# A change to a kernel

A Trainium2 kernel in raw Bass. Each change is traced through the code before it is run; then its result is given, and at the end why.

## The inputs

From the reference program:

~~~python
D_MODEL = 1024
BATCH = 1
SEQ = 256
DEPTH = 1
N_META = 16
D_SSM = D_MODEL // 2
SSM_GROUP = 16
N_SSM_GROUPS = D_SSM // SSM_GROUP
SSM_STATE = 64
D_CONV = D_MODEL // 2
CONV_WIDTH = 31
N_EXPERTS = 32
TOP_K = 4
D_EXPERT = D_MODEL
SWIGLU_LIMIT = 7.0
SWIGLU_ALPHA = 1.702
RMS_EPS = 1e-6
LN_EPS = 1e-5
DT_MIN = 1e-3
DT_MAX = 1e-1
D_IN_PROJ = D_SSM + 2 * D_CONV + 2 * D_MODEL
kernel_name = "hybrid_s5_conformer_moe_block"
~~~

The reference program's inputs, by name, type and shape:

~~~text
x: float32 [1, 256, 1024]
meta_tokens: float32 [16, 1024]
norm_mix_g: float32 [1, 1024]
w_in: float32 [1, 1024, 3584]
ssm_a_re: float32 [1, 32, 64]
ssm_a_im: float32 [1, 32, 64]
ssm_log_dt: float32 [1, 32]
ssm_b_re: float32 [1, 32, 64, 16]
ssm_b_im: float32 [1, 32, 64, 16]
ssm_c_re: float32 [1, 32, 16, 64]
ssm_c_im: float32 [1, 32, 16, 64]
ssm_d: float32 [1, 512]
w_s5_lin: float32 [1, 512, 1024]
w_s5_gate: float32 [1, 512, 1024]
conv_dw_w: float32 [1, 31, 1, 512]
conv_dw_b: float32 [1, 512]
conv_ln_g: float32 [1, 512]
conv_ln_b: float32 [1, 512]
w_conv_out: float32 [1, 512, 1024]
w_out: float32 [1, 1024, 1024]
norm_ffn_g: float32 [1, 1024]
router_w: float32 [1, 1024, 32]
router_b: float32 [1, 32]
w_gate_up: float32 [1, 32, 1024, 2048]
b_gate_up: float32 [1, 32, 2048]
w_down: float32 [1, 32, 1024, 1024]
b_down: float32 [1, 32, 1024]
norm_final_g: float32 [1024]
~~~

## The kernel

This version passes the check below. Parts that the changes do not touch are left out, as marked.

~~~python
from contextlib import ExitStack
import numpy as np
import concourse.bass as bass
from concourse import mybir
F32 = mybir.dt.float32
BF16 = mybir.dt.bfloat16
I32 = mybir.dt.int32
ALU = mybir.AluOpType
ACT = mybir.ActivationFunctionType
AX_X = mybir.AxisListType.X
P = 128
D = 1024
KT = D // P
S = 256
ST = S // P
META = 16
L = S + META
DS = D // 2
MT = DS // P
PM = MT - 1
NB = 16
QB = NB // MT
TAPS = 31
HALO = TAPS - 1 - META
EXP = 32
TOPK = 4
BS = 64
NBLK = EXP + (S * TOPK) // BS - 1
NBC = NBLK + 1
PAIR = 2
NPAIR = KT // PAIR
AHEAD = 2
TURNS = 5
EPS_RMS, EPS_LN = 1e-6, 1e-5
LIMIT, ALPHA = 7.0, 1.702
SLOT = 2048
NSLOT = 12
MSLOT = 7
NCK = L // 2
MC = META // 2
SC = S // 2
NPH = 26
SH = 4
TG = (TAPS + SH - 1) // SH
CW = HALO + L + 2
XW = S + SH * (TG - 1)
MAGIC = 1.5 * 2.0 ** 23
TWO_PI = (6.28125, 0.0019350051879882812, 3.0199159819567e-07)
LN2 = (0.693359375, -2.12194440e-4)
BIG = 9999.0
def build(nc, T, out):
    with ExitStack() as ctx:
        def sb(name, shape, dt=F32):
            return ctx.enter_context(nc.sbuf_tensor(name, shape, dt))
        def sem(name):
            return ctx.enter_context(nc.semaphore(name))
        Y_AT = NSLOT * SLOT
        G_AT = Y_AT + MT * S
        B_AT = G_AT + QB * L
        A_AT = B_AT + KT * L
# ... lines 61 to 65 left out
        early = sb("early", [P, 2048 + 2 * QB * L])
# ... lines 67 to 70 left out
        rW = sb("rW", [P, 1024])
        def view(r, at, *dims, rows=P, dt=F32):
            n = 1
            for d in dims:
# ... lines 75 to 130 left out
        h2 = view(rX, 0, ST, D)
# ... lines 132 to 138 left out
        hf = view(late, 0, ST, D)
# ... lines 140 to 143 left out
        hp = view(rC, 0, 3, ST, D, dt=BF16)
# ... lines 145 to 176 left out
        nbb = view(rC, 3072 + 512, P, rows=EXP)
        ident = sb("ident", [P, P])
        ones = sb("ones", [P, P])
        invc = sb("invc", [P, P])
# ... lines 181 to 206 left out
        ps = ctx.enter_context(nc.psum_tensor("ps", [P, 8, 512], F32))
# ... lines 208 to 217 left out
        h_tr, h_raw, gmix_in, gmix_tr = sem("h_tr"), sem("h_raw"), sem("gmix_in"), sem("gmix_tr")
        h_scaled, u_scaled, gmix_cols = sem("h_scaled"), sem("u_scaled"), sem("gmix_cols")
        par_tr, par_cols, disc_rows = sem("par_tr"), sem("par_cols"), sem("disc_rows")
        disc_tr, phases, sines, etab = sem("disc_tr"), sem("phases"), sem("sines"), sem("etab")
        bc_ready, bc_tr, bc_cols = sem("bc_ready"), sem("bc_tr"), sem("bc_cols")
        k_mm, drive_mm, drive_sb, drive_used = sem("k_mm"), sem("drive_mm"), sem("drive_sb"), sem("drive_used")
        kf_ready, states, y_mm, ya_ready = sem("kf_ready"), sem("states"), sem("y_mm"), sem("ya_ready")
        mm, mm_act, mm_dve, wo_used = sem("mm"), sem("mm_act"), sem("mm_dve"), sem("wo_used")
        glu, mean_mm, centred, squared, var_mm = (sem("glu"), sem("mean_mm"), sem("centred"), sem("squared"),
                                                  sem("var_mm"))
        var_ready, ln_root, ln_ready, conv_act = sem("var_ready"), sem("ln_root"), sem("ln_ready"), sem("conv_act")
        merge_ready, h2_ready, hf_ready = sem("merge_ready"), sem("h2_ready"), sem("hf_ready")
        h2T_act, h2T_dve, part1, rest1, part2, parts = (sem("h2T_act"), sem("h2T_dve"), sem("part1"), sem("rest1"),
                                                        sem("part2"), sem("parts"))
        logit_mm, top1, exps, masks, count_mm, pos_ready = (sem("logit_mm"), sem("top1"), sem("exps"), sem("masks"),
                                                            sem("count_mm"), sem("pos_ready"))
        plan_tr, plan_cols, plan_mm, plan_sel, plan = (sem("plan_tr"), sem("plan_cols"), sem("plan_mm"),
                                                       sem("plan_sel"), sem("plan"))
        onehot_ready, gather_mm, xT_ready = sem("onehot_ready"), sem("gather_mm"), sem("xT_ready")
        gu_done, dn_done, g1_ready, sg_ready, act_ready = (sem("gu_done"), sem("dn_done"), sem("g1_ready"),
                                                           sem("sg_ready"), sem("act_ready"))
        wsel_ready, act_tr, sel_tr, actT_ready, selT_ready = (sem("wsel_ready"), sem("act_tr"), sem("sel_tr"),
                                                              sem("actT_ready"), sem("selT_ready"))
        y_ready, scattered, blk_step, l1_ready = sem("y_ready"), sem("scattered"), sem("blk_step"), sem("l1_ready")
        stored, bq_zero, bgu_in, rw_in, bias_parts = (sem("stored"), sem("bq_zero"), sem("bgu_in"), sem("rw_in"),
# ... lines 243 to 262 left out
        N_IN, N_LOADS = len(in_cols), len(loads)
        PE_ORDER = []
# ... lines 265 to 269 left out
        def slot(n, dims):
            return view(ring, (n % MSLOT) * SLOT, *dims)
        USES = ["act"] * (2 * N_IN) + ["dve"] * (2 * KT)
        S5_USE, CO_USE = 2 * N_IN, 2 * N_IN + KT
        BANK = [4, 5, 6, 7, 0, 1]
        def bank(use):
            return BANK[(use - S5_USE) % 6]
        def emptied(eng, use):
            who = USES[use]
            eng.wait_ge(mm_act if who == "act" else mm_dve, USES[:use + 1].count(who))
        def used_up(eng, n):
            if n < N_IN:
                eng.wait_ge(mm, 2 * n + 2)
            elif n < N_IN + 4:
                eng.wait_ge(mm, S5_USE + 4 * ((n - N_IN) // 2 + 1))
            else:
                eng.wait_ge(mm, CO_USE + 4 * (n - N_IN - 3))
        gsl = [[view(ring, n * PAIR * SLOT, PAIR * SLOT) for n in range(NPAIR)] for odd in range(2)]
        gsl[1][0], gsl[1][1] = view(late, 0, PAIR * SLOT), view(early, 0, PAIR * SLOT)
        DN_AT, DN_ODD = KT * SLOT, KT * 1024
        dsl = [[view(ring, DN_AT + odd * DN_ODD + h * 4096, 4096) for h in range(2)] for odd in range(2)]
        def gu_rows(e, n):
            rows = T["w_gate_up"][0, e].rearrange("o (p k) n -> p (o k) n", k=KT)
            return rows[:, PAIR * n:PAIR * n + PAIR, :].rearrange("p k n -> p (k n)")
        def dn_rows(e, h):
            rows = T["w_down"][0, e].rearrange("o (h p j) n -> p (o h) (j n)", h=2, j=4)
            return rows[:, h, :]
        block = ctx.enter_context(nc.Block())
        @block.sync
        def _(sp):
            sp.dma_start(xin[0:P, 0, :], T["x"][0, 0:P, :]).then_inc(x_in[0], 16)
            sp.dma_start(xin[0:P, 1, :], T["x"][0, P:S, :]).then_inc(x_in[1], 16)
            def load(n):
                if n >= MSLOT:
                    used_up(sp, n - MSLOT)
                dims = (KT, 256) if n < N_IN else (MT, 512)
                sp.dma_start(slot(n, dims), loads[n]).then_inc(slot_in[n % MSLOT], 16)
            def whole(tail):
                sp.nop().then_inc(tail, 16)
            def first_gu(e, n):
                sp.dma_start(gsl[e][n], gu_rows(slice(e, e + 1), n)).then_inc(gu_in[e][n], 16)
            def first_dn(e, h):
                sp.dma_start(dsl[e][h], dn_rows(slice(e, e + 1), h)).then_inc(dn_in[e][h], 16)
            for n in range(2):
                load(n)
# ... lines 315 to 319 left out
            for name, at, n in (("ssm_d", 8, 4), ("conv_dw_b", 12, 4), ("conv_ln_g", 16, 4), ("conv_ln_b", 20, 4),
                                ("norm_ffn_g", 24, 8)):
                sp.dma_start(rows1[at:at + n, :], T[name].rearrange("o (m p) -> (o m) p", p=P)).then_inc(rows_in, 16)
            for n in range(2, 4):
                load(n)
# ... lines 325 to 338 left out
            sp.dma_start(taps, T["conv_dw_w"][0].rearrange("j o c -> (j o) c")[:, PM * P:].rearrange("j p -> p j"),
                         allow_slow_non_contiguous=True).then_inc(taps_in, 16)
            for n in range(N_IN, N_IN + 3):
                load(n)
            sp.wait_ge(drive_mm, MT)
            sp.dma_start(h2[:, 0, :], T["x"][0, 0:P, :]).then_inc(xres_in, 16)
            sp.dma_start(h2[:, 1, :], T["x"][0, P:S, :]).then_inc(xres_in, 16)
            for n in range(N_IN + 3, N_IN + 5):
                load(n)
            def load_wo(n):
                sp.dma_start(wo[n], wout[:, 2 * n:2 * n + 2, :]).then_inc(wo_in[n], 16)
# ... lines 350 to 362 left out
            for n in range(1, 4):
                load_wo(n)
            first_gu(0, 3)
            whole(gu_tail)
            used_up(sp, N_IN + 1)
            first_gu(0, 0)
            sp.wait_ge(ln_ready, 1)
            sp.dma_start(gffn, T["norm_ffn_g"][0:1, :].to_broadcast([P, D])).then_inc(late_in, 16)
            used_up(sp, N_IN + 3)
            first_gu(0, 1)
            used_up(sp, N_IN + 5)
            first_gu(0, 2)
            sp.wait_ge(wo_used, 2)
            first_dn(1, 0)
            sp.wait_ge(y_ready, 1)
            for h in range(2):
                sp.dma_start(ysb[64 * h:64 * h + EXP, :], T["b_down"][0, :, 512 * h:512 * h + 512]).then_inc(bdown_in, 16)
            sp.wait_ge(wo_mm, 2 * ST)
            first_dn(1, 1)
            whole(dn_tail)
            sp.wait_ge(parts, 2 * ST)
            first_gu(1, 0)
            sp.wait_ge(count_mm, 1)
            first_gu(1, 1)
            sp.wait_ge(plan, 1)
            def used_by(e):
                return sp.value_load(blk_last[0:1, bass.ds(e, 1)], min_val=0, max_val=NBLK - 1)
            def load_gu(e, odd, first, until, last):
                for n in range(first, until):
                    sp.wait_ge(gu_done, last * KT + PAIR * (n + 1))
                    sp.dma_start(gsl[odd][n], gu_rows(bass.ds(e, 1), n)).then_inc(gu_in[odd][n], 16)
                if until == NPAIR:
                    whole(gu_tail)
            def load_dn(e, odd, last):
                for h in range(2):
                    sp.wait_ge(dn_done, last * KT + 4 * (h + 1))
                    sp.dma_start(dsl[odd][h], dn_rows(bass.ds(e, 1), h)).then_inc(dn_in[odd][h], 16)
                whole(dn_tail)
            def load_last(last, before):
                e, odd = EXP - 1, (EXP - 1) % 2
                load_gu(e, odd, AHEAD, NPAIR - 1, last)
                sp.wait_ge(gu_done, last * KT + KT)
                rows = gu_rows(slice(e, e + 1), NPAIR - 1)
                sp.dma_start(gsl[odd][NPAIR - 1][:, 0:SLOT], rows[:, 0:SLOT]).then_inc(gu_in[odd][NPAIR - 1], 16)
                sp.dma_start(gsl[odd][NPAIR - 1][:, SLOT:], rows[:, SLOT:]).then_inc(gu_tail, 16)
                sp.wait_ge(dn_done, before * KT + 4)
                sp.dma_start(dsl[odd][0], dn_rows(slice(e, e + 1), 0)).then_inc(dn_in[odd][0], 16)
                sp.wait_ge(dn_done, before * KT + KT)
                rows = dn_rows(slice(e, e + 1), 1)
                sp.dma_start(dsl[odd][1][:, 0:SLOT], rows[:, 0:SLOT]).then_inc(dn_in[odd][1], 16)
                sp.dma_start(dsl[odd][1][:, SLOT:], rows[:, SLOT:]).then_inc(dn_tail, 16)
# ... lines 414 to 418 left out
            def in_step(e, odd):
                load_dn(e + 1, 1 - odd, used_by(e - 1))
                last = used_by(e)
                load_gu(e + 1, 1 - odd, AHEAD, NPAIR, last)
                load_gu(e + 2, odd, 0, AHEAD, last)
# ... lines 424 to 439 left out
            for c in range(ST):
                sp.wait_ge(result[c], 1)
                sp.dma_start(out[0, c * P:(c + 1) * P, :], h2[:, c, :]).then_inc(stored, 16)
            sp.wait_ge(stored, 16 * ST)
        @block.gpsimd
        def _(pool):
            n = [0]
            def link(ins):
                n[0] += 1
                ins.then_inc(pool_step, 1)
                pool.wait_ge(pool_step, n[0])
            link(nc.gpsimd.memset(ident[:, :], 0.0))
            nc.gpsimd.affine_select(out=ident[:, :], in_=ident[:, :], compare_op=ALU.not_equal, fill=1.0, base=0,
                                    pattern=[[-1, P]], channel_multiplier=1).then_inc(consts, 1)
            nc.gpsimd.memset(ones[:, :], 1.0).then_inc(consts, 1)
            nc.gpsimd.memset(invc[:, :], 1.0 / DS).then_inc(consts, 1)
            nc.gpsimd.iota(pidx[:, :], pattern=[[0, 1]], base=0, channel_multiplier=1,
                           allow_small_or_imprecise_dtypes=True).then_inc(consts, 1)
            nc.gpsimd.iota(expo[:, :], pattern=[[1, 17]], base=0, channel_multiplier=0,
                           allow_small_or_imprecise_dtypes=True).then_inc(consts, 1)
            link(nc.gpsimd.memset(seg[:, :], 1.0))
            link(nc.gpsimd.affine_select(out=seg[:, :], in_=seg[:, :], compare_op=ALU.is_ge, fill=0.0, base=0,
                                         pattern=[[-16, 8]], channel_multiplier=1))
            nc.gpsimd.affine_select(out=seg[:, :], in_=seg[:, :], compare_op=ALU.is_ge, fill=0.0, base=15,
                                    pattern=[[16, 8]], channel_multiplier=-1).then_inc(consts, 1)
            nc.gpsimd.memset(cin[:, :, 0:HALO], 0.0)
            nc.gpsimd.memset(cin[:, :, HALO + L:CW], 0.0).then_inc(consts, 1)
            pool.wait_ge(h_tr, KT)
            pool.wait_ge(sumsq, 1)
            pool.wait_ge(disc_rows, 1)
            pool.wait_ge(h_scaled, KT)
            nc.gpsimd.memset(bq, 0.0).then_inc(bq_zero, 1)
            def tap_matrices(m):
                nc.gpsimd.tensor_tensor(wtap, sel32[:, :].unsqueeze(1).unsqueeze(1).to_broadcast([P, TG, MT, 32]),
                                        cw[:, :, MT * m:MT * m + MT].unsqueeze(3).to_broadcast([P, TG, MT, 32]),
                                        ALU.mult).then_inc(taps_ready, 1)
            pool.wait_ge(cw_ready, 1)
            tap_matrices(0)
            pool.wait_ge(mm_act, 12)
            nc.gpsimd.tensor_tensor(cin[:, :, HALO:HALO + L], cin[:, :, HALO:HALO + L], cgate, ALU.mult
                                    ).then_inc(glu, 1)
            for m in range(1, PM):
                pool.wait_ge(conv_mm, m)
                tap_matrices(m)
            pool.wait_ge(shifts, 16 * MT * SH)
            pool.wait_ge(conv_dve, 1)
            link(nc.gpsimd.memset(upper, 1.0))
            nc.gpsimd.affine_select(out=upper, in_=upper, compare_op=ALU.is_gt, fill=0.0, base=0,
                                    pattern=[[1, P]], channel_multiplier=-1).then_inc(late_consts, 1)
            nc.gpsimd.memset(onesb, 1.0).then_inc(late_consts, 1)
            nc.gpsimd.iota(slots, pattern=[[0, 2], [1, BS]], base=0, channel_multiplier=0,
                           allow_small_or_imprecise_dtypes=True).then_inc(late_consts, 1)
            nc.gpsimd.iota(blks, pattern=[[1, NBC]], base=0, channel_multiplier=0,
                           allow_small_or_imprecise_dtypes=True).then_inc(late_consts, 1)
            link(nc.gpsimd.memset(tri, 1.0))
            nc.gpsimd.affine_select(out=tri, in_=tri, compare_op=ALU.is_ge, fill=0.0, base=0,
                                    pattern=[[1, EXP]], channel_multiplier=-1).then_inc(late_consts, 1)
            pool.wait_ge(ln_ready, 1)
            nc.gpsimd.memset(ebias, 0.0).then_inc(late_consts, 1)
            pool.wait_ge(merge_ready, KT)
            nc.gpsimd.memset(selT, 0.0).then_inc(late_consts, 1)
            pool.wait_ge(bias_parts, 1)
            nc.gpsimd.memset(ysb, 0.0).then_inc(y_ready, 1)
            for c in range(ST):
                for a in range(2):
                    pool.wait_ge(part1, 2 * c + a + 1)
                    at = slice(512 * a, 512 * a + 512)
                    nc.gpsimd.tensor_tensor(hf[:, c, at], hf[:, c, at], hp[:, 0, c, at], ALU.subtract).then_inc(rest1, 1)
                for a in range(2):
                    pool.wait_ge(part2, 2 * c + a + 1)
                    at = slice(512 * a, 512 * a + 512)
                    nc.gpsimd.tensor_tensor(hp[:, 2, c, at], hf[:, c, at], hp[:, 1, c, at], ALU.subtract).then_inc(parts, 1)
        @block.scalar
        def _(act):
            n = [0]
            def link(ins):
                n[0] += 1
                ins.then_inc(act_step, 1)
                act.wait_ge(act_step, n[0])
            act.dma_start(xin[0:META, 2, :], T["meta_tokens"]).then_inc(x_in[2], 16)
            act.dma_start(rows1[0:8, :], T["norm_mix_g"].rearrange("o (m p) -> (o m) p", p=P)).then_inc(gmix_in, 16)
            act.dma_start(ldt, T["ssm_log_dt"].rearrange("o (b g) -> (o b) g", g=2)).then_inc(par_in, 16)
            act.dma_start(arow[:, 2, :], T["ssm_a_re"].rearrange("o (b g) p -> (o b) (g p)", g=2)).then_inc(par_in, 16)
            act.dma_start(arow[:, 3, :], T["ssm_a_im"].rearrange("o (b g) p -> (o b) (g p)", g=2)).then_inc(par_in, 16)
# ... lines 524 to 533 left out
            def empty_z(z):
# ... lines 535 to 539 left out
                elif z < 12:
                    m = 2 * ((z - 4) // 4) + z % 2
                    if (z - 4) % 4 < 2:
                        ins = nc.scalar.copy(cin[:, m, HALO:HALO + L], ps[:, b, 0:L])
                    else:
                        ins = nc.scalar.activation(cgate[:, m, :], ps[:, b, 0:L], ACT.Sigmoid)
                else:
                    ins = nc.scalar.activation(gates[:, z - 12, :], ps[:, b, 0:S], ACT.Sigmoid)
                ins.then_inc(mm_act, 1)
            def empty_drive(m):
                act.wait_ge(drive_mm, m + 1)
                if m >= 2:
                    act.wait_ge(drive_used, m - 1)
                nc.scalar.copy(drive[m % 2].rearrange("p r j n -> p j r n"),
                               ps[:, 4:8, 0:L].rearrange("p j (r n) -> p j r n", n=NCK)).then_inc(drive_sb, 1)
            def gelu(m):
                act.wait_ge(y_mm, m + 1)
                nc.scalar.activation(ya[:, m, :].rearrange("p (n t) -> p t n", t=2),
                                     ps[:, 2 + 2 * (m // 2), (m % 2) * S:(m % 2) * S + S].rearrange(
                                         "p (t n) -> p t n", n=SC), ACT.Gelu).then_inc(ya_ready, 1)
            def sine_tables():
                act.wait_ge(phases, 1)
                nc.scalar.activation(es[:, :, :], phase, ACT.Sin).then_inc(sines, 1)
                nc.scalar.activation(ec[:, :, :], phase, ACT.Sin, scale=0.5).then_inc(sines, 1)
            def empty_bc():
                act.wait_ge(bc_tr, 24)
                for r in range(2):
                    nc.scalar.copy(bT[:, 2 * r:2 * r + 2, :, :].rearrange("p a m c -> p (a m c)"),
                                   ps[:, 4 + 2 * r:6 + 2 * r, :].rearrange("p a c -> p (a c)")).then_inc(bc_cols, 1)
                nc.scalar.copy(cT.rearrange("p r b c -> p (r b c)"), ps[:, 2:4, :].rearrange("p a c -> p (a c)")
                               ).then_inc(bc_cols, 1)
# ... lines 571 to 588 left out
            def s5_gate(k):
                act.wait_ge(mm, S5_USE + k + 1)
                if k >= 2:
                    act.wait_ge(merge_ready, k - 1)
                nc.scalar.activation(sig[:, k % 2, :], ps[:, bank(S5_USE + k), S:2 * S], ACT.Sigmoid
                                     ).then_inc(gated, 1)
# ... lines 595 to 608 left out
            for c in range(ST):
                act.wait_ge(h2_tr, 2 * c + 1)
                nc.scalar.copy(h2T[:, 0:4, c * P:(c + 1) * P], ps[:, 2 * c, :].rearrange("p (k t) -> p k t", t=P)
                               ).then_inc(h2T_act, 1)
                act.wait_ge(h2_ready, 2 * c + 2)
                nc.scalar.activation(squares, h2[:, c, :], ACT.Square, accum_out=ss[:, c:c + 1]).then_inc(sumsq, 1)
                act.wait_ge(ms_ready, 2 + c)
                nc.scalar.activation(ss[:, 9 + c:10 + c], ss[:, 6 + c:7 + c], ACT.Sqrt).then_inc(root, 1)
                for a in range(2):
                    act.wait_ge(hf_ready, 2 * c + a + 1)
                    nc.scalar.copy(hp[:, 0, c, 512 * a:512 * a + 512], hf[:, c, 512 * a:512 * a + 512]).then_inc(part1, 1)
                for a in range(2):
                    act.wait_ge(rest1, 2 * c + a + 1)
                    nc.scalar.copy(hp[:, 1, c, 512 * a:512 * a + 512], hf[:, c, 512 * a:512 * a + 512]).then_inc(part2, 1)
                act.wait_ge(top1, c + 1)
                nc.scalar.activation(ex[:, c, :], lg[:, c, :], ACT.Exp, bias=rs1[:, c:c + 1]).then_inc(exps, 1)
                if c == 0:
                    link(nc.scalar.activation(ss[:, 15:16], ss[:, 14:15], ACT.Sqrt))
            act.wait_ge(gather_mm, 1)
            nc.scalar.copy(xT, ps[:, 3, :].rearrange("p (k s) -> p k s", s=BS)).then_inc(xT_ready, 1)
            act.wait_ge(plan, 1)
            total = act.value_load(blk_until[0:1, EXP - 1:EXP], min_val=EXP, max_val=NBLK)
            nc.scalar.copy(ss[:, 15:16], ss[:, 14:15]).then_inc(table, 1)
            def one_block(i):
                act.wait_ge(table, 2 * i + 1)
# ... lines 634 to 658 left out
            act.wait_ge(final_scale, 1)
            nc.scalar.activation(h2[:, 0, :], scaled[:, 0, :], ACT.Copy, scale=ss[:, 12:13]).then_inc(result[0], 1)
        @block.vector
        def _(dve):
            n = [0]
            def link(ins):
                n[0] += 1
                ins.then_inc(dve_step, 1)
                dve.wait_ge(dve_step, n[0])
            def rsqrt(at, width):
                a, r, o, t = (ss[:, k + at:k + at + width] for k in (6, 9, 12, 9))
                link(nc.vector.reciprocal(o, r))
                link(nc.vector.tensor_tensor(t, a, o, ALU.mult))
                link(nc.vector.tensor_tensor(t, t, o, ALU.mult))
                link(nc.vector.tensor_scalar(t, t, -0.5, 1.5, ALU.mult, ALU.add))
                link(nc.vector.tensor_tensor(o, o, t, ALU.mult))
# ... lines 675 to 692 left out
            def wrap(x, k):
                link(nc.vector.tensor_scalar(k, x, 1.0 / (2 * np.pi), MAGIC, ALU.mult, ALU.add))
                link(nc.vector.tensor_scalar(k, k, -MAGIC, None, ALU.add))
                for c in TWO_PI:
                    link(nc.vector.scalar_tensor_tensor(x, k, -c, x, ALU.mult, ALU.add))
                link(nc.vector.tensor_scalar(x, x, -3.1415925, 3.1415925, ALU.max, ALU.min))
# ... lines 699 to 737 left out
            TT = nc.vector.tensor_tensor
# ... lines 739 to 809 left out
                def e1(t):
                    return t[:, bs, 0:17].unsqueeze(3).to_broadcast([P, 8, 17, 8])
                def e2(t):
                    return t[:, bs, 17:25].unsqueeze(2).to_broadcast([P, 8, 17, 8])
                def grid(t):
                    return t.rearrange("p j (a b) -> p j a b", b=8)
# ... lines 816 to 870 left out
            link(TT(cptmp, crb, aib, ALU.mult))
            TT(cp[:, 1, :, :, :], cp[:, 1, :, :, :], cptmp, ALU.subtract).then_inc(cp_ready, 1)
            recurrence(1)
            tables(1)
# ... lines 875 to 897 left out
            def s5_merge(n):
                use = S5_USE + n
                dve.wait_ge(gated, n + 1)
                dve.wait_ge(mm, use + 1)
                link(TT(mtmp, ps[:, bank(use), 0:S], sig[:, n % 2, :], ALU.mult))
                nc.vector.engine_nop().then_inc(mm_dve, 1)
                TT(merged[:, n, :], mtmp, gates[:, n, :], ALU.mult).then_inc(merge_ready, 1)
                dve.wait_ge(merge_ready, n + 1)
# ... lines 906 to 915 left out
            link(nc.vector.tensor_copy(bp, bgu))
            link(TT(bgu, bgu, bp, ALU.subtract))
            link(nc.vector.tensor_copy(bg2, bgu))
            link(TT(bgu, bgu, bg2, ALU.subtract))
            link(nc.vector.tensor_copy(bp[32:64, :], bg2[32:64, :]))
            link(nc.vector.tensor_copy(bp[64:96, :], bgu[64:96, :]))
# ... lines 922 to 928 left out
            def second_norm(c):
                for h in range(2):
                    dve.wait_ge(wo_mm, 2 * c + h + 1)
                    part = h2[:, c, 512 * h:512 * h + 512]
                    TT(part, part, ps[:, 4 + 2 * c + h, :], ALU.add).then_inc(h2_ready, 1)
                dve.wait_ge(h2_ready, 2 * c + 2)
# ... lines 935 to 937 left out
                dve.wait_ge(sumsq, 2 + c)
                nc.vector.tensor_scalar(ss[:, 6 + c:7 + c], ss[:, c:c + 1], 1.0 / D, EPS_RMS, ALU.mult, ALU.add
                                        ).then_inc(ms_ready, 1)
                dve.wait_ge(root, 2 + c)
                rsqrt(c, 1)
                for a in range(2):
                    ks = slice(4 * a, 4 * a + 4)
                    nc.vector.scalar_tensor_tensor(hf[:, c, :].rearrange("t (k p) -> t k p", p=P)[:, ks, :],
                                                   h2[:, c, :].rearrange("t (p k) -> t k p", k=KT)[:, ks, :],
                                                   ss[:, 12 + c:13 + c],
                                                   gffn.rearrange("t (p k) -> t k p", k=KT)[:, ks, :], ALU.mult, ALU.mult
                                                   ).then_inc(hf_ready, 1)
            def choose(c):
                dve.wait_ge(logit_mm, c + 1)
                link(nc.vector.scalar_tensor_tensor(lg[:, c, :], ps[:, 2 * c, 0:EXP], ss[:, 12 + c:13 + c], rb,
                                                    ALU.mult, ALU.add))
                link(nc.vector.max(v8[:, c, :], lg[:, c, :]))
                nc.vector.tensor_scalar(rs1[:, c:c + 1], v8[:, c, 0:1], -1.0, None, ALU.mult).then_inc(top1, 1)
                v4 = v8[:, c, TOPK - 1:TOPK].to_broadcast([P, EXP])
                TT(eq[:, c, :], lg[:, c, :], v4, ALU.is_equal)
                link(TT(gt[:, c, :], lg[:, c, :], v4, ALU.is_gt))
                nc.vector.tensor_reduce(rs1[:, 2 + c:3 + c], gt[:, c, :], AX_X, ALU.add)
                link(nc.vector.tensor_tensor_scan(ce[:, c, :], ones[:, 0:EXP], eq[:, c, :], 0.0, ALU.mult, ALU.add))
                link(nc.vector.tensor_scalar(rs1[:, 4 + c:5 + c], rs1[:, 2 + c:3 + c], -1.0, float(TOPK), ALU.mult,
                                             ALU.add))
                link(nc.vector.scalar_tensor_tensor(ce[:, c, :], ce[:, c, :], rs1[:, 4 + c:5 + c], eq[:, c, :],
                                                    ALU.is_le, ALU.mult))
                link(TT(mask[:, c, :], gt[:, c, :], ce[:, c, :], ALU.add))
                nc.vector.tensor_copy(maskb[:, c, :], mask[:, c, :]).then_inc(masks, 1)
                link(nc.vector.tensor_scalar(posm[:, c, :], mask[:, c, :], -BIG, BIG, ALU.mult, ALU.add))
            def weigh(c):
                dve.wait_ge(exps, c + 1)
                link(TT(ex[:, c, :], ex[:, c, :], mask[:, c, :], ALU.mult))
                link(nc.vector.tensor_reduce(rs1[:, 6 + c:7 + c], ex[:, c, :], AX_X, ALU.add))
                link(nc.vector.reciprocal(rs1[:, 8 + c:9 + c], rs1[:, 6 + c:7 + c]))
                link(nc.vector.tensor_scalar(comb[:, c, :], ex[:, c, :], rs1[:, 8 + c:9 + c], None, ALU.mult))
            def ebias_for(i):
                return nc.vector.tensor_copy(ebias[:, 0, 0:BS], bk[:, bass.ds(i, 1)].to_broadcast([P, BS]))
            def onehot_for():
                for c in range(ST):
                    ins = nc.vector.tensor_scalar(onehot[:, c, :], slots[:, 0, :], cur[:, c:c + 1], None, ALU.is_equal)
                return ins
            link(nc.vector.tensor_scalar(bk[:, 0:1], pmod[:, :], 0.0, None, ALU.is_equal))
            ebias_for(0)
            second_norm(0)
            choose(0)
            weigh(0)
            second_norm(1)
            choose(1)
            dve.wait_ge(count_mm, 1)
            cnt, nb = rs1[0:EXP, 13:14], rs1[0:EXP, 11:12]
            nc.vector.tensor_copy(cnt, ps[0:EXP, 1, 96:97])
            link(TT(posm, posm, ps[:, 1, 0:ST * EXP].rearrange("p (c e) -> p c e", e=EXP), ALU.add))
            link(nc.vector.tensor_copy(cur[:, 0:2], posm[:, :, 0]))
            onehot_for().then_inc(onehot_ready, 1)
            link(nc.vector.tensor_scalar(nb, cnt, float(BS), 1.0, ALU.is_gt, ALU.add))
            for b in range(2, S // BS):
                link(nc.vector.scalar_tensor_tensor(nb, cnt, float(BS * b), nb, ALU.is_gt, ALU.add))
            nc.vector.engine_nop().then_inc(blocks_ready, 1)
            dve.wait_ge(plan_tr, 1)
            link(nc.vector.tensor_copy(rs1[0:EXP, 12:13], ps[0:EXP, 2, 32:33]))
            nc.vector.tensor_scalar(nbb, ones[0:EXP, :], nb, None, ALU.mult)
            nc.vector.tensor_copy(blk_until[:, :], ps[0:1, 2, 64:64 + EXP])
            nc.vector.tensor_scalar(blk_last[:, :], ps[0:1, 2, 64:64 + EXP], -1.0, None, ALU.add)
            link(nc.vector.tensor_scalar(cmp, blks[0:EXP, :], rs1[0:EXP, 12:13], None, ALU.is_ge))
            nc.vector.engine_nop().then_inc(plan_cols, 1)
            dve.wait_ge(plan_mm, 1)
            link(nc.vector.tensor_copy(blk_expert[:, :], ps[0:1, 2, 128:128 + NBC]))
            link(nc.vector.tensor_scalar(blk_odd[:, :], blk_expert[:, :], 1, None, ALU.bitwise_and))
            nc.vector.engine_nop().then_inc(plan, 1)
            link(nc.vector.tensor_scalar(bk, ps[:, 2, 128:128 + NBC], pmod[:, :], None, ALU.is_equal))
            link(TT(off, blks, ps[:, 2, 192:192 + NBC], ALU.subtract))
            link(nc.vector.tensor_scalar(off, off, float(BS), None, ALU.mult))
            weigh(1)
# ... lines 1012 to 1018 left out
            sel = ps[:, 2, 0:4 * NBC].rearrange("p (a b) -> p a b", b=NBC)
            link(TT(blkcol[:, 0:2, :], sel[:, 0:2, :], off.unsqueeze(1).to_broadcast([P, 2, NBC]), ALU.subtract))
            link(nc.vector.tensor_copy(blkcol[:, 2:4, :], sel[:, 2:4, :]))
            nc.vector.engine_nop().then_inc(blk_step, 1)
# ... lines 1023 to 1062 left out
            nc.vector.scalar_tensor_tensor(h2[:, 1, 512:], ps[:, 7, :], ss[:, 13:14], gfin[:, 512:], ALU.mult, ALU.mult)
            nc.vector.tensor_scalar(h2[:, 1, 0:512], scaled[:, 1, 0:512], ss[:, 13:14], None, ALU.mult).then_inc(result[1], 1)
        @block.tensor
        def _(pe):
            pe.wait_ge(consts, 7)
            pe.wait_ge(gmix_in, 16)
            nc.tensor.transpose(ps[:, 7, L:L + 8], rows1[0:8, :], ident[0:8, 0:8]).then_inc(gmix_tr, 1)
            for c, rows, at in ((2, META, 0), (0, P, META), (1, P, META + P)):
                pe.wait_ge(x_in[c], 16)
# ... lines 1072 to 1078 left out
            def row_scales():
                pe.wait_ge(scales, 3)
                for c, rows, b, at in ((2, META, 4, 0), (0, P, 4, META), (1, P, 5, 0)):
                    ins = nc.tensor.matmul(ps[:, b, L + at:L + at + rows], ones[0:rows, :], diag[0:rows, c, 0:rows],
                                           start=True, stop=True)
                ins.then_inc(rbc_mm, 1)
            def discretised():
                pe.wait_ge(disc_rows, 1)
                for c in range(4):
                    ins = nc.tensor.transpose(ps[:, 6, L + NB * c:L + NB * c + NB], arow[:, c, :], ident[0:NB, 0:NB])
                ins.then_inc(disc_tr, 1)
# ... lines 1090 to 1106 left out
            def parameters():
                pe.wait_ge(rows_in, 16 * 5)
                pe.wait_ge(tap_in, 16 * (TG + 1))
                nc.tensor.transpose(ps[:, 2, 128:160], rows1, ident[0:32, 0:32]).then_inc(par_tr, 1)
                nc.tensor.transpose(ps[:, 2, 0:P], rows2, ident[:, :]).then_inc(par_tr, 1)
            def transposed_bc():
                pe.wait_ge(bc_ready, 8)
                pe.wait_ge(cw_ready, 1)
                for a in range(4):
                    for m in range(MT):
                        nc.tensor.transpose(ps[:, 4 + a, m * P:(m + 1) * P],
                                            bq[:, a, m * QB:(m + 1) * QB, :, :].rearrange("p j g h -> p (j g h)"),
                                            ident[:, :]).then_inc(bc_tr, 1)
                for ri in range(2):
                    for m in range(MT):
# ... lines 1122 to 1124 left out
            def kernels():
                pe.wait_ge(bc_cols, 3)
                for m in range(MT):
                    for lag in range(2):
                        at = (2 * (m % 2) + lag) * P
                        for ri in range(2):
                            ins = nc.tensor.matmul(
                                ps[:, 2 + m // 2, at:at + P],
                                bq[:, 2 * ri + 1 - lag, m * QB:(m + 1) * QB, :, :].rearrange("p j g h -> p (j g h)"),
                                cT[:, ri, m * QB:(m + 1) * QB, :].rearrange("p j c -> p (j c)"), start=(ri == 0),
                                stop=(ri == 1))
                ins.then_inc(k_mm, 1)
# ... lines 1137 to 1181 left out
            def mean():
                pe.wait_ge(conv_sb, PM)
                pe.wait_ge(conv_dve, 1)
                for m in range(MT):
                    ins = nc.tensor.matmul(ps[:, 3, 0:S], invc[:, :], cacc[:, m, :], start=(m == 0), stop=(m == MT - 1))
                ins.then_inc(mean_mm, 1)
            def variance():
                pe.wait_ge(squared, 1)
                for m in range(MT):
                    ins = nc.tensor.matmul(ps[:, 3, S:2 * S], invc[:, :], csq[:, m, :], start=(m == 0),
                                           stop=(m == MT - 1))
                ins.then_inc(var_mm, 1)
# ... lines 1194 to 1243 left out
            def residual_cols(c):
                for h in range(2):
                    pe.wait_ge(h2_ready, 2 * c + h + 1)
                    if c == 0:
                        pe.wait_ge(merge_ready, 2 * KT)
                    for k in range(4 * h, 4 * h + 4):
                        ins = nc.tensor.transpose(ps[:, 2 * c + h, (k % 4) * P:(k % 4) * P + P],
                                                  h2[:, c, k * P:(k + 1) * P], ident[:, :])
                    ins.then_inc(h2_tr, 1)
            def logits(c):
                pe.wait_ge(h2T_act, c + 1)
                pe.wait_ge(h2T_dve, c + 1)
                pe.wait_ge(rw_ready, 1)
                for k in range(KT):
                    ins = nc.tensor.matmul(ps[:, 2 * c, 0:EXP], h2T[:, k, c * P:(c + 1) * P], rw[:, k, :],
                                           start=(k == 0), stop=(k == KT - 1))
                ins.then_inc(logit_mm, 1)
# ... lines 1261 to 1271 left out
                                               w[:, k % 2, 512 * h:512 * h + 512], start=(k == 0), stop=(k == KT - 1))
                        if k == KT - 1:
                            ins.then_inc(wo_mm, 1)
                    if c == 1:
                        if k % 2 and k < KT - 1:
                            ins.then_inc(wo_used, 1)
                        if k == 1:
                            residual_cols(0)
                        if k == 3:
                            logits(0)
            residual_cols(1)
            logits(1)
            def residual(c):
                for h in range(2):
                    nc.tensor.matmul(ps[:, 4 + 2 * c + h, :], ident[:, :], h2[:, c, 512 * h:512 * h + 512], start=True,
                                     stop=False, skip_group_check=True)
            def gather(first, until):
                for k in range(first, until):
                    for c in range(ST):
                        for part in range(3):
                            ins = nc.tensor.matmul(ps[:, 3, k * BS:(k + 1) * BS], hp[:, part, c, k * P:(k + 1) * P],
                                                   onehot[:, c, :], start=(c == 0 and part == 0),
                                                   stop=(c == 1 and part == 2))
                return ins
            def scatter(last=False):
                for c in range(ST):
                    for h in range(2):
                        ins = nc.tensor.matmul(ps[:, 4 + 2 * c + h, :], selT[64 * h:64 * h + 64, c * P:(c + 1) * P],
                                               ysb[64 * h:64 * h + 64, :], start=False, stop=False,
                                               skip_group_check=True, tile_position=(64 * h, 0))
                        if last:
                            ins.then_inc(scattered, 1)
            def gate_up(e, odd, first, until):
                for k in range(PAIR * first, PAIR * until):
                    n = k // PAIR
                    if k % PAIR == 0:
                        if n < AHEAD:
                            pe.wait_ge(gu_in[odd][n], e * 8 + 16 - 8 * odd)
                        else:
                            pe.wait_ge(gu_in[0][n], e * 16 + 16)
                    elif n == NPAIR - 1:
                        pe.wait_ge(gu_tail, e * 16 + 16)
                    for a in range(2):
                        for h in range(2):
                            at = (k % PAIR) * SLOT + a * D + 512 * h
                            ins = nc.tensor.matmul(ps[64 * h:64 * h + 64, a, :], xT[:, k, :], gsl[odd][n][:, at:at + 512],
                                                   start=False, stop=(k == KT - 1), skip_group_check=True,
                                                   tile_position=(0, 64 * h))
                    ins.then_inc(gu_done, 1)
            def down(e, odd):
                for k in range(KT):
                    if k % 4 == 0:
                        pe.wait_ge(dn_in[odd][k // 4], e * 8 + 16 - 8 * odd)
                    elif k == 6:
                        pe.wait_ge(dn_tail, e * 16 + 16)
                    for h in range(2):
                        at = (k % 4) * 1024 + 512 * h
                        ins = nc.tensor.matmul(ps[64 * h:64 * h + 64, 2, :],
                                               actT[:, k % 4, 64 * (k // 4):64 * (k // 4) + 64],
                                               dsl[odd][k // 4][:, at:at + 512], start=(k == 0), stop=(k == KT - 1),
                                               skip_group_check=True, tile_position=(0, 64 * h))
                    ins.then_inc(dn_done, 1)
            def bias():
                for a in range(2):
                    for h in range(2):
                        nc.tensor.matmul(ps[64 * h:64 * h + 64, a, :], ebias[0:96, 0, 0:BS],
                                         bp[:, a * D + 512 * h:a * D + 512 * h + 512], start=True, stop=False,
                                         skip_group_check=True, tile_position=(0, 64 * h))
            def middle(i):
                pe.wait_ge(y_ready, i + 1)
# ... lines 1342 to 1345 left out
                for j in range(4):
                    ins = nc.tensor.transpose(ps[:, 0, j * P:(j + 1) * P], l1.rearrange("p (n j) -> p j n", j=4)[:, j, :],
                                              ident[:, :])
                ins.then_inc(act_tr, 1)
                pe.wait_ge(wsel_ready, i + 1)
                for c in range(ST):
                    ins = nc.tensor.transpose(ps[:, 1, c * P:(c + 1) * P], wsel[:, c, :], ident[:, :])
                ins.then_inc(sel_tr, 1)
                gather(2, KT).then_inc(gather_mm, 1)
# ... lines 1355 to 1359 left out
                bias()
                pe.wait_ge(xT_ready, i + 1)
                with pe.If(odd < 1):
                    gate_up(e, 0, 0, AHEAD)
                with pe.If(odd > 0):
                    gate_up(e, 1, 0, AHEAD)
                gate_up(e, 0, AHEAD, NPAIR)
                middle(i)
                with pe.If(odd < 1):
                    down(e, 0)
                with pe.If(odd > 0):
                    down(e, 1)
            residual(0)
            residual(1)
            pe.wait_ge(late_consts, 7)
            pe.wait_ge(masks, 2)
            nc.tensor.matmul(ps[:, 1, 0:EXP], upper, maskb[:, 0, :], start=True, stop=True)
            nc.tensor.matmul(ps[:, 1, EXP:2 * EXP], onesb, maskb[:, 0, :], start=True, stop=False)
            nc.tensor.matmul(ps[:, 1, EXP:2 * EXP], upper, maskb[:, 1, :], start=False, stop=True)
            for c in range(ST):
                ins = nc.tensor.matmul(ps[0:EXP, 1, 96:97], maskb[:, c, :], onesb[:, 0:1], start=(c == 0), stop=(c == 1))
            ins.then_inc(count_mm, 1)
            pe.wait_ge(onehot_ready, 1)
            bias()
            pe.wait_ge(parts, 2 * ST - 1)
            gather(0, KT // 2)
            pe.wait_ge(parts, 2 * ST)
            gather(KT // 2, KT).then_inc(gather_mm, 1)
            pe.wait_ge(blocks_ready, 1)
            nb = rs1[0:EXP, 11:12]
            nc.tensor.matmul(ps[0:EXP, 2, 32:33], tri, nb, start=True, stop=True)
            nc.tensor.matmul(ps[0:1, 2, 64:64 + EXP], nb, tri, start=True, stop=True).then_inc(plan_tr, 1)
            pe.wait_ge(xT_ready, 1)
            gate_up(0, 0, 0, 1)
            pe.wait_ge(plan_cols, 1)
            nc.tensor.matmul(ps[:, 2, 128:128 + NBC], ones[0:EXP, :], cmp, start=True, stop=True)
            nc.tensor.matmul(ps[:, 2, 192:192 + NBC], nbb, cmp, start=True, stop=True).then_inc(plan_mm, 1)
            gate_up(0, 0, 1, 2)
            pe.wait_ge(pos_ready, 1)
            for a, t in enumerate((posm, comb)):
                for c in range(ST):
                    ins = nc.tensor.transpose(ps[0:EXP, 2, (2 * a + c) * P:(2 * a + c + 1) * P], t[:, c, :], ident[:, :])
            ins.then_inc(pc_tr, 1)
            gate_up(0, 0, 2, 3)
            pe.wait_ge(selT_ready, 1)
            for a in range(4):
                ins = nc.tensor.matmul(ps[:, 2, a * NBC:(a + 1) * NBC], pcT[:, a, :], bk[0:EXP, :], start=True, stop=True)
            ins.then_inc(plan_sel, 1)
            gate_up(0, 0, 3, NPAIR)
# ... lines 1409 to 1421 left out
            pe.wait_ge(selT_ready, total + 1)
            scatter(last=True)
_INS = ["x", "meta_tokens", "norm_mix_g", "w_in", "ssm_a_re", "ssm_a_im", "ssm_log_dt", "ssm_b_re", "ssm_b_im",
        "ssm_c_re", "ssm_c_im", "ssm_d", "w_s5_lin", "w_s5_gate", "conv_dw_w", "conv_dw_b", "conv_ln_g", "conv_ln_b",
        "w_conv_out", "w_out", "norm_ffn_g", "router_w", "router_b", "w_gate_up", "b_gate_up", "w_down", "b_down",
        "norm_final_g"]
def kernel(**inputs):
    import concourse.bacc as bacc
    from concourse.bass_utils import run_bass_kernel_spmd as run
    nc = bacc.Bacc("TRN2", target_bir_lowering=False, num_devices=1)
    arrays, aps = {}, {}
    for name in _INS:
        a = np.ascontiguousarray(inputs[name])
        arrays[f"in_{name}"] = a
        aps[name] = nc.dram_tensor(f"in_{name}", a.shape, mybir.dt.from_np(a.dtype), kind="ExternalInput").ap()
    out = nc.dram_tensor("out", (1, S, D), F32, kind="ExternalOutput").ap()
    build(nc, aps, out)
    r = run(nc, [arrays], core_ids=[0])
    return r.results[0]["out"]
~~~

## The check

Each version is built for the chip and then run in the instruction-level simulator with its race detector on. The run must end, and the outputs must be finite and agree with the reference within bounds. A version can fail by a data race, a semaphore race, a deadlock, NaN or inf, wrong values, a read of memory that it has not written, or a refusal by the build. The simulator fills memory that was never written with NaN and refuses most reads of bytes that still belong to an earlier tile.

## Change 1, to the kernel above

~~~diff
--- before.py
+++ after.py
@@ -227,6 +227,7 @@
                                                   sem("var_mm"))
         var_ready, ln_root, ln_ready, conv_act = sem("var_ready"), sem("ln_root"), sem("ln_ready"), sem("conv_act")
         merge_ready, h2_ready, hf_ready = sem("merge_ready"), sem("h2_ready"), sem("hf_ready")
+        rest_dve, parts_dve = sem("rest_dve"), sem("parts_dve")
         h2T_act, h2T_dve, part1, rest1, part2, parts = (sem("h2T_act"), sem("h2T_dve"), sem("part1"), sem("rest1"),
                                                         sem("part2"), sem("parts"))
         logit_mm, top1, exps, masks, count_mm, pos_ready = (sem("logit_mm"), sem("top1"), sem("exps"), sem("masks"),
@@ -380,7 +381,8 @@
             sp.wait_ge(wo_mm, 2 * ST)
             first_dn(1, 1)
             whole(dn_tail)
-            sp.wait_ge(parts, 2 * ST)
+            sp.wait_ge(parts, 2)
+            sp.wait_ge(parts_dve, 2)
             first_gu(1, 0)
             sp.wait_ge(count_mm, 1)
             first_gu(1, 1)
@@ -500,15 +502,14 @@
             nc.gpsimd.memset(selT, 0.0).then_inc(late_consts, 1)
             pool.wait_ge(bias_parts, 1)
             nc.gpsimd.memset(ysb, 0.0).then_inc(y_ready, 1)
-            for c in range(ST):
-                for a in range(2):
-                    pool.wait_ge(part1, 2 * c + a + 1)
-                    at = slice(512 * a, 512 * a + 512)
-                    nc.gpsimd.tensor_tensor(hf[:, c, at], hf[:, c, at], hp[:, 0, c, at], ALU.subtract).then_inc(rest1, 1)
-                for a in range(2):
-                    pool.wait_ge(part2, 2 * c + a + 1)
-                    at = slice(512 * a, 512 * a + 512)
-                    nc.gpsimd.tensor_tensor(hp[:, 2, c, at], hf[:, c, at], hp[:, 1, c, at], ALU.subtract).then_inc(parts, 1)
+            for a in range(2):
+                pool.wait_ge(part1, a + 1)
+                at = slice(512 * a, 512 * a + 512)
+                nc.gpsimd.tensor_tensor(hf[:, 0, at], hf[:, 0, at], hp[:, 0, 0, at], ALU.subtract).then_inc(rest1, 1)
+            for a in range(2):
+                pool.wait_ge(part2, a + 1)
+                at = slice(512 * a, 512 * a + 512)
+                nc.gpsimd.tensor_tensor(hp[:, 2, 0, at], hf[:, 0, at], hp[:, 1, 0, at], ALU.subtract).then_inc(parts, 1)
         @block.scalar
         def _(act):
             n = [0]
@@ -618,7 +619,10 @@
                     act.wait_ge(hf_ready, 2 * c + a + 1)
                     nc.scalar.copy(hp[:, 0, c, 512 * a:512 * a + 512], hf[:, c, 512 * a:512 * a + 512]).then_inc(part1, 1)
                 for a in range(2):
-                    act.wait_ge(rest1, 2 * c + a + 1)
+                    if c == 0:
+                        act.wait_ge(rest1, a + 1)
+                    else:
+                        act.wait_ge(rest_dve, a + 1)
                     nc.scalar.copy(hp[:, 1, c, 512 * a:512 * a + 512], hf[:, c, 512 * a:512 * a + 512]).then_inc(part2, 1)
                 act.wait_ge(top1, c + 1)
                 nc.scalar.activation(ex[:, c, :], lg[:, c, :], ACT.Exp, bias=rs1[:, c:c + 1]).then_inc(exps, 1)
@@ -947,6 +951,16 @@
                                                    ss[:, 12 + c:13 + c],
                                                    gffn.rearrange("t (p k) -> t k p", k=KT)[:, ks, :], ALU.mult, ALU.mult
                                                    ).then_inc(hf_ready, 1)
+            def first_rest():
+                for a in range(2):
+                    dve.wait_ge(part1, 2 + a + 1)
+                    at = slice(512 * a, 512 * a + 512)
+                    TT(hf[:, 1, at], hf[:, 1, at], hp[:, 0, 1, at], ALU.subtract).then_inc(rest_dve, 1)
+            def last_part():
+                for a in range(2):
+                    dve.wait_ge(part2, 2 + a + 1)
+                    at = slice(512 * a, 512 * a + 512)
+                    TT(hp[:, 2, 1, at], hf[:, 1, at], hp[:, 1, 1, at], ALU.subtract).then_inc(parts_dve, 1)
             def choose(c):
                 dve.wait_ge(logit_mm, c + 1)
                 link(nc.vector.scalar_tensor_tensor(lg[:, c, :], ps[:, 2 * c, 0:EXP], ss[:, 12 + c:13 + c], rb,
@@ -964,6 +978,8 @@
                                                     ALU.is_le, ALU.mult))
                 link(TT(mask[:, c, :], gt[:, c, :], ce[:, c, :], ALU.add))
                 nc.vector.tensor_copy(maskb[:, c, :], mask[:, c, :]).then_inc(masks, 1)
+                if c == 1:
+                    first_rest()
                 link(nc.vector.tensor_scalar(posm[:, c, :], mask[:, c, :], -BIG, BIG, ALU.mult, ALU.add))
             def weigh(c):
                 dve.wait_ge(exps, c + 1)
@@ -990,6 +1006,7 @@
             link(TT(posm, posm, ps[:, 1, 0:ST * EXP].rearrange("p (c e) -> p c e", e=EXP), ALU.add))
             link(nc.vector.tensor_copy(cur[:, 0:2], posm[:, :, 0]))
             onehot_for().then_inc(onehot_ready, 1)
+            last_part()
             link(nc.vector.tensor_scalar(nb, cnt, float(BS), 1.0, ALU.is_gt, ALU.add))
             for b in range(2, S // BS):
                 link(nc.vector.scalar_tensor_tensor(nb, cnt, float(BS * b), nb, ALU.is_gt, ALU.add))
@@ -1281,8 +1298,8 @@
                             logits(0)
             residual_cols(1)
             logits(1)
-            def residual(c):
-                for h in range(2):
+            def residual(c, first, until):
+                for h in range(first, until):
                     nc.tensor.matmul(ps[:, 4 + 2 * c + h, :], ident[:, :], h2[:, c, 512 * h:512 * h + 512], start=True,
                                      stop=False, skip_group_check=True)
             def gather(first, until):
@@ -1369,8 +1386,8 @@
                     down(e, 0)
                 with pe.If(odd > 0):
                     down(e, 1)
-            residual(0)
-            residual(1)
+            residual(0, 0, 2)
+            residual(1, 0, 1)
             pe.wait_ge(late_consts, 7)
             pe.wait_ge(masks, 2)
             nc.tensor.matmul(ps[:, 1, 0:EXP], upper, maskb[:, 0, :], start=True, stop=True)
@@ -1379,11 +1396,13 @@
             for c in range(ST):
                 ins = nc.tensor.matmul(ps[0:EXP, 1, 96:97], maskb[:, c, :], onesb[:, 0:1], start=(c == 0), stop=(c == 1))
             ins.then_inc(count_mm, 1)
+            residual(1, 1, 2)
             pe.wait_ge(onehot_ready, 1)
             bias()
-            pe.wait_ge(parts, 2 * ST - 1)
+            pe.wait_ge(parts, 2)
+            pe.wait_ge(parts_dve, 1)
             gather(0, KT // 2)
-            pe.wait_ge(parts, 2 * ST)
+            pe.wait_ge(parts_dve, 2)
             gather(KT // 2, KT).then_inc(gather_mm, 1)
             pe.wait_ge(blocks_ready, 1)
             nb = rs1[0:EXP, 11:12]
~~~

### Trace

1. Hunks in order.
 - Two semaphores are added: `rest_dve`, `parts_dve`.
 - sync: `parts >= 2*ST` (4) becomes `parts >= 2` plus `parts_dve >= 2`, before `first_gu(1, 0)` into `late`.
 - gpsimd: the c=1 half of both subtract loops goes; `rest1` and `parts` now end at 2.
 - scalar: for c=1, the wait on `rest1` becomes one on `rest_dve`, values 1 and 2.
 - vector: `first_rest` (hf[:,1] minus hp[:,0,1]) runs inside `choose(1)` after `masks`; `last_part` (into hp[:,2,1]) runs after `onehot_ready`.
 - tensor: `residual` takes a range of halves; bank 7 moves behind `count_mm`. The gather waits become `parts >= 2`, `parts_dve >= 1`, then `parts_dve >= 2`.

2. Semaphore arithmetic. ScalarE increments `part1` and `part2` twice per c, so 4 each. Pool waits 1, 2 on each. VectorE waits `2 + a + 1`, which is 3 and 4. `rest_dve` has two increments and waits of 1, 2. `parts_dve` has two increments; tensor waits 1 and 2, sync waits 2. Each of these semaphores has one incrementing engine in the printed code, and each value is reached by exactly one increment. No printed wait asks `rest1` or `parts` for more than 2. Parts of one_block, middle and kernel are left out; a leftover wait there cannot be seen and is not assumed.

3. Can ScalarE overwrite or misread hf[:,1]? For a=0, second_norm(1) writes hf[:,1] and increments `hf_ready` to 3; ScalarE waits 3, copies into hp[:,0,1,0:512], `part1` = 3. VectorE waits `part1 >= 3` and subtracts in place, so its write follows ScalarE's read. The same wait covers VectorE's read of its own earlier hf write, since part1 follows `hf_ready`. ScalarE then waits `rest_dve >= 1` and reads the remainder into hp[:,1,1]. The a=1 trip runs with 4, 4, 2 on the disjoint columns 512:1024. These accesses are ordered by completion increments, not by issue.

4. Is the read of hf[:,1] in `last_part` a same-engine read after write without a wait? The Trainium skill's VectorE page warns that the pipeline drain does not make that safe. Here `dve.wait_ge(part2, 3)` stands in front, and ScalarE raises `part2` to 3 only after `rest_dve >= 1`, the completion of the write. For a=1 it is 4 after `rest_dve >= 2`. hp[:,1,1], the other operand, is what that ScalarE copy produced. The hazard is closed through ScalarE.

5. Operands. hf is F32, hp is BF16, all in SBUF and spanning 128 partitions from partition 0. The two inputs share a start quadrant, so the two-quadrant hang does not arise. F32 minus BF16 on VectorE already occurs in the form `TT(bgu, bgu, bp, ALU.subtract)`; a BF16 output is an output conversion and not an accumulation, computed FP32 internally. `TT` is bound earlier in the vector body. In-place output has the same pattern as its first input, and tensor_tensor has no two-port mode.

6. Deadlock, walked across engines. ScalarE c=0 needs `rest1` 1, 2 from Pool and `top1` 1 from choose(0), both independent of the new code. VectorE weigh(0) waits `exps` 1, raised at the end of ScalarE c=0. In c=1, ScalarE copies h2T early, then needs `h2_ready` 4, `ms_ready` 3 and `hf_ready` 3, 4, all from second_norm(1), then raises `part1` 3, 4 and waits `rest_dve`. VectorE choose(1) waits `logit_mm` 2, which needs h2T_act 2 and h2T_dve 2; ScalarE's share comes before its new wait. It passes `top1` 2, `masks` 2, then first_rest waits `part1` 3, 4, already on the way. ScalarE gets `rest_dve`, raises `part2` 3, 4, and passes `top1 >= 2`. No cycle there.

7. Tail of the same walk. VectorE then waits `count_mm`. The tensor engine needs `masks` 2 and `late_consts` 7; Pool's seven late increments precede its subtractions. count_mm fires, `residual(1,1,2)` runs, and it waits `onehot_ready`. VectorE raises that before `last_part`, whose `part2` waits depend only on ScalarE. Then the tensor engine meets `parts_dve` 1 and 2, gathers, and waits `blocks_ready`, which VectorE raises after last_part. ScalarE waits `gather_mm` only after finishing the c loop. weigh(1)'s `exps` 2 is also free of the gather. All edges go forward.

8. Gather data. `gather(0, 4)` reads columns 0:512 of hp for three parts and both c. `parts >= 2` covers hp[:,2,0] wholly and, through Pool's `part2` waits, parts 0 and 1 of c=0. `parts_dve >= 1` implies `part2 >= 3`, hence parts 0 and 1 of c=1, a=0. The second half has `parts_dve >= 2`. Every read has its writer behind it.

9. Does `first_gu(1, 0)` overwrite hf early? Its 4096 floats at `late` 0 cover hf's 2048. hf[:,0] is last read by Pool under `parts` 2, hf[:,1] under `parts_dve` 2, and ScalarE's reads are behind part2 4. The rest of that view holds buffers whose layout is left out; the new pair also implies `part2` 4 as the former value 4 did, and lies later on VectorE. `first_gu(1, 1)` keeps `count_mm`.

10. PSUM. Bank 7's residual write follows residual_cols(1)'s `h2_ready >= 4`, which completes VectorE's read of bank 7. Meanwhile VectorE reads bank 1 for cnt and posm; a write to bank 7 does not meet it. h2[:,1,512:] is not rewritten until the outputs, and scatter comes later on the tensor queue, so start=True still precedes start=False in bank 7. `ins.then_inc(count_mm, 1)` precedes the call and stays on the count matmul.

11. Neighbours on VectorE. mask is linked before first_rest, and the later posm link reads mask only. After last_part, the linked nb operation reads cnt, which the earlier linked posm add follows in the in-order queue and whose completion was awaited. hp[:,2,1] ends at float 3072 of rC, and `nbb` starts at 3584, so they are disjoint. Earlier Pool users of rC are behind Pool's `rest1`, which ScalarE awaited in c=0 before `part2` 3.

12. Two extra semaphores: the total is not formable from the printed lines. Weighing: no fault was found. The riskiest new access is last_part's read of hf[:,1], closed by `dve.wait_ge(part2, 2 + a + 1)`. The values computed are the same differences on another FP32 engine. The forecast is a pass, with residual doubt from unseen waits and layout.

Verdict before the run: it passes the check (chance of passing: 88 in 100).

### Result

The version failed with a data race.

~~~text
RaceCondition: Single-core race (core 0)
WRITE(early) without proper synchronization with prior op READ(early) which is PE instruction #707, but this WRITE is only synchronized with PE instructions through #706. The current op is SDMA packets on HWDGE queue of SP (qSPDynamicHW) engines 0,1,2,3,4,5,6,7,8,9,10,11,12,13,14,15 (#80 on engine 0).
Prior Instruction I-2948 :  PE Matmult out=[dt.float32@ps_set+3584:[[4096, 128], [1, 512]]] in=[dt.float32@early_set+1536:[[4224, 128], [1, 512]], dt.float32@ident_set:[[128, 128], [1, 128]]] start_tensor_calc=True stop_tensor_calc=False tile_size=(128, 128) tile_position=(0, 0) 
Current Instruction I-164 :  SP DMACopy wait:S[count_mm]>=1 out=[dt.float32@early_set:[[4224, 128], [1, 4096]]] in=[dt.float32@in_w_gate_up_set+2101248:[[16384, 128], [1, 4096]]] queue=qSPDynamicHW mode=Copy oob_is_err=True cce_op=AluOpType.bypass single_packet=False ant_dge_precooked=True  update:S[gu_odd1]+=16
~~~

## Trying a fix

The PE read at `early` + 1536 with output `ps` + 3584 is the residual matmul of `h2[:, 1, 512:]` (1024 + 512) into bank 7 (7 * 512). The SP write is `first_gu(1, 1)`: source offset 2101248 is 2097152 + 4096, expert 1, n = 1, and `gsl[1][1]` covers `early` floats 0 to 4096. Its `count_mm >= 1` used to follow every residual read. Change 1 put `residual(1, 1, 2)` one matmul behind that increment: PE #707, while the write is ordered only through #706. The other three residual reads still precede it. A repair must signal completion of #707 before the DMA. A second `count_mm` increment on that matmul, with SP waiting for 2, keeps the move and lets VectorE go on at 1. Waiting on `gather_mm` would also hold the load behind work that does not read `h2`.

~~~diff
--- before.py
+++ after.py
@@ -385,5 +385,5 @@
             sp.wait_ge(parts_dve, 2)
             first_gu(1, 0)
-            sp.wait_ge(count_mm, 1)
+            sp.wait_ge(count_mm, 2)
             first_gu(1, 1)
             sp.wait_ge(plan, 1)
@@ -1301,6 +1301,7 @@
             def residual(c, first, until):
                 for h in range(first, until):
-                    nc.tensor.matmul(ps[:, 4 + 2 * c + h, :], ident[:, :], h2[:, c, 512 * h:512 * h + 512], start=True,
-                                     stop=False, skip_group_check=True)
+                    ins = nc.tensor.matmul(ps[:, 4 + 2 * c + h, :], ident[:, :], h2[:, c, 512 * h:512 * h + 512], start=True,
+                                           stop=False, skip_group_check=True)
+                return ins
             def gather(first, until):
                 for k in range(first, until):
@@ -1397,5 +1398,5 @@
                 ins = nc.tensor.matmul(ps[0:EXP, 1, 96:97], maskb[:, c, :], onesb[:, 0:1], start=(c == 0), stop=(c == 1))
             ins.then_inc(count_mm, 1)
-            residual(1, 1, 2)
+            residual(1, 1, 2).then_inc(count_mm, 1)
             pe.wait_ge(onehot_ready, 1)
             bias()
~~~

SP now waits for the completion of the last `h2` residual read. VectorE still waits for `count_mm` 1; the second increment comes from the same in-order PE stream after the counted one, so it is safe. PE raises 2 before it waits for `onehot_ready`, so no cycle appears, and no semaphore is added. Doubt remains about left-out views that share `late` or `rC` with the moved subtractions, and about left-out waits on `count_mm`. Chance of passing: 90 in 100.

The patched version passed the check.

The pass confirms that the second `count_mm` increment, with SP waiting for 2, orders the reported pair, and that the doubts about left-out views and waits did not show as faults; the patched version was not run on a chip. It cures the fault. The load gives up its overlap with the moved matmul; no part of the change is given up, and VectorE still proceeds at 1.

## Why change 1 failed

The deciding rule, that an increment covers nothing issued after it, follows from the code and the message. Before the change, `residual(0)` and `residual(1)` preceded the count matmuls. The Trainium skill's TensorE page says matmuls complete in program order, so `count_mm` covered them.

On a chip nothing orders the two either: the DMA may overwrite h2 with expert weights while the matmul streams it, corrupting the residual. How often is not run.

The trace in hindsight. Step 9 went wrong: "`first_gu(1, 1)` keeps `count_mm`". It treated an unchanged wait as unchanged protection and never asked what lies in `early` or who reads it last. `h2 = view(rX, 0, ST, D)` hides the parent tensor, since rX's definition is left out, but the printed `gsl[1][1] = ... view(early, 0, PAIR * SLOT)` shows a load into that buffer, released by `count_mm`. The moved matmul was the one tensor read shifted across that increment, which was enough to ask where its operand lies.

Step 10 examined the moved matmul only for bank 7 and said of its input that "h2[:,1,512:] is not rewritten until the outputs". It looked for writes under the name h2 and missed the weight load through another view of the same bytes.

Step 7 noted that `residual(1,1,2)` follows `count_mm` and checked only for deadlock. That deadlock walk and the gather data in step 8 hold; the patched version passed with both unchanged.

Step 12 repeated the gap: it found no fault and named the read of `hf[:, 1]` in `last_part` as the riskiest new access. That read is guarded by a wait, while the moved matmul's read of `h2` had lost its guard.

To carry over. When a read or a write is moved past a semaphore increment on its own engine, list every wait on that semaphore and check whether the accesses it releases touch, through any view, the bytes that the moved instruction reads or writes. Where they conflict, look for another wait that still orders the two.
